# A change to a kernel

A Trainium2 kernel in Tile for eight cores. Each change is traced through the code before it is run; then its result is given, and at the end why.

## The inputs

From the reference program:

~~~python
D_MODEL = 1024
BATCH = 1
SEQ = 256
DEPTH = 2
GRID_W = 64
CTX_LEN = 256
CHUNK = 128
Q_BLOCK = 128
ROPE_THETA = 10000.0
EPS = 1e-6
A_GROUPS = 4
A_GROUP_DIM = 128
A_WIDTH = A_GROUPS * A_GROUP_DIM
B_HEADS = 4
B_KV_HEADS = 2
B_HEAD_DIM = 128
B_Q_WIDTH = B_HEADS * B_HEAD_DIM
B_KV_WIDTH = B_KV_HEADS * B_HEAD_DIM
AB_IN_WIDTH = 2 * A_WIDTH + B_Q_WIDTH + 2 * B_KV_WIDTH
AB_OUT_WIDTH = A_WIDTH + B_Q_WIDTH
C_HEADS = 8
C_Q_RANK = 384
C_KV_RANK = 256
C_NOPE = 128
C_ROPE = 64
C_V = 128
D_FF = 2816
N_EXPERTS = 8
TOP_K = 2
D_FF_EXPERT = 3584
kernel_name = 'hybrid_gmlp_gqa_mla_moe_diffusion_trunk'
~~~

The reference program's inputs, by name, type and shape, before any split over the cores:

~~~text
x: bfloat16 [1, 256, 1024]
c: bfloat16 [1, 1024]
ctx: bfloat16 [1, 256, 1024]
c_ctx: bfloat16 [1024]
ada_w: bfloat16 [2, 1024, 6144]
ada_b: bfloat16 [2, 6144]
g_pre_mix: bfloat16 [2, 1024]
g_post_mix: bfloat16 [2, 1024]
g_pre_ffn: bfloat16 [2, 1024]
g_post_ffn: bfloat16 [2, 1024]
ab_w_in: bfloat16 [1, 1024, 2048]
a_norm_g: bfloat16 [1, 512]
a_ws: bfloat16 [1, 4, 128, 128]
a_bs: bfloat16 [1, 4, 128]
b_qnorm_g: bfloat16 [1, 128]
b_knorm_g: bfloat16 [1, 128]
ab_w_out: bfloat16 [1, 1024, 1024]
ffn_w_in: bfloat16 [1, 1024, 5632]
ffn_w_out: bfloat16 [1, 2816, 1024]
mla_w_dq: bfloat16 [1, 1024, 384]
mla_qnorm_g: bfloat16 [1, 384]
mla_w_uq: bfloat16 [1, 384, 1536]
mla_w_dkv: bfloat16 [1, 1024, 320]
mla_kvnorm_g: bfloat16 [1, 256]
mla_w_ukv: bfloat16 [1, 256, 2048]
mla_w_o: bfloat16 [1, 1024, 1024]
moe_router: bfloat16 [1, 1024, 8]
moe_w_in: bfloat16 [1, 8, 1024, 7168]
moe_w_out: bfloat16 [1, 8, 3584, 1024]
~~~

## The kernel

This version passes the check below. Parts that the changes do not touch are left out, as marked.

~~~python
import numpy as np
import concourse.bass as bass
import concourse.tile as tile
from concourse import mybir
ACT = mybir.ActivationFunctionType
ALU = mybir.AluOpType
AX = mybir.AxisListType
F16, BF, F32 = mybir.dt.float16, mybir.dt.bfloat16, mybir.dt.float32
G = [list(range(8))]
EPS = 1e-6
ALL8 = ("core_a", "core_b", "hbm")
def input_shard_spec():
    return {
        "ada_w": (None, None, ALL8),
        "ada_b": (None, ALL8),
        "ffn_w_out": (None, ALL8, None),
        "mla_w_uq": (None, None, ALL8),
        "mla_w_ukv": (None, None, ALL8),
        "moe_w_in": (None, ALL8, None, None),
        "moe_w_out": (None, ALL8, None, None),
    }
def _rope(rot_dim):
    row = np.repeat(np.arange(4, dtype=np.float32), 64)
    col = np.tile(np.arange(64, dtype=np.float32), 4)
    nf = rot_dim // 4
    inv = (np.float32(10000.0) ** (-np.arange(nf, dtype=np.float32) / np.float32(nf))).astype(np.float32)
    ang = np.stack([row[:, None] * inv, col[:, None] * inv], axis=1)
    ang = np.broadcast_to(ang[:, :, None, :], (256, 2, 2, nf)).reshape(256, rot_dim)
    return np.cos(ang).astype(np.float32), np.sin(ang).astype(np.float32)
def kernel(tc, ins, outs):
    nc = tc.nc
    V, S, P, T = nc.vector, nc.scalar, nc.gpsimd, nc.tensor
    dma = nc.sync.dma_start
    out = outs[0]
    consts = np.zeros((128, 512), np.float32)
    consts[:, 0:128] = np.eye(128)
    consts[:, 128:256] = np.triu(np.ones((128, 128)), 1)
    consts[:, 256:384] = np.arange(128)[None, :]
    consts[:, 384:512] = 1.0
    cos_b, sin_b = _rope(128)
    sgn = np.ones((2, 2, 32), np.float32)
    sgn[:, 0] = -1
    rtab = np.concatenate([cos_b, sin_b * sgn.reshape(1, 128)], axis=1)
    cos_c, sin_c = _rope(64)
    pos = np.array([s * 128 + r * 16 + i for r in range(8) for s in range(2) for i in range(16)])
    ctab = np.stack([cos_c[pos].T, sin_c[pos].T], axis=1)
    c_dram = nc.inline_tensor(consts, name="c_consts")
    r_dram = nc.inline_tensor(np.ascontiguousarray(rtab), name="c_rtab")
    m_dram = nc.inline_tensor(np.ascontiguousarray(ctab), name="c_ctab")
    e_dram = nc.inline_tensor(np.eye(8, dtype=np.float32), name="c_eye8")
    pid = nc.sync.partition_id()
    s_ = pid % 2
    o_ = 1 - s_
    g_ = pid // 2
    kv_ = pid // 4
    POOL_BYTES = 202 * 1024
    LNEXP, GELU, SILU = "natural_log_exp_and_others", "gelu_apprx_tanh_and_others", "silu_and_others"
    last_fn = [None]
    NOSYNC = mybir.DependencyInfo(mybir.DependencyClass.NoSync, mybir.DependencyReason.DATA)
    def behind(x):
        if last_fn[0] is not None:
            tc.add_manual_dep(x.ins, last_fn[0], NOSYNC, reason="act order")
        last_fn[0] = x.ins.name
        return x
    def load_set(name):
        tc.keep_in_program_order(behind(S.preload_act_table_set(name)))
    def fn(*a, **k):
        return behind(S.activation(*a, **k))
    load_set(LNEXP)
    with (
        tc.sbuf_pool(name="big", bufs=1) as big,
        tc.psum_pool(name="ps", bufs=8) as pp,
        tc.sbuf_pool(name="tmp", bufs=1) as tmp,
    ):
        live = []
        ph_ = [0]
        pending = []
        def phase(n):
            ph_[0] = n
            while pending and pending[0][0] <= n:
                pending.pop(0)[1]()
        def later(n, dst, src):
            pending.append((n, lambda: dma(out=dst, in_=src)))
        def t_(shape, dt, name, a=None, e=None):
            a = ph_[0] if a is None else a
            e = a + 1 if e is None else e
            n = 1
            for d in shape[1:]:
                n *= d
            n = (n * (4 if dt == F32 else 2) + 63) // 64 * 64
            off = 0
            for o, m in sorted((o, m) for o, m, x, y in live if x <= e and a <= y):
                if o - off >= n:
                    break
                off = max(off, o + m)
            assert off + n <= POOL_BYTES, (name, off + n, a, e)
            live.append((off, n, a, e))
            return big.tile(shape, dt, name=name, offset=off)
        def bank(dt=F32, cols=None):
            return pp.tile([128, cols or (512 if dt == F32 else 1024)], dt, name="bank", tag="b")
        def exch(dst, src, pat, stream, kind):
            with tc.collective(replica_groups=G, shared_outs=[dst[:]], sems=1, stream=stream) as cc:
                (r,) = cc.sems
                inc = cc.remote_dma_broadcast_einops(dst[:], src[:], remote_sem=r, **{kind: pat})
                cc.wait_inc(r, inc, acquire=[dst[:]])
        ada = [t_([128, 8, 768], BF, "ada0", 0, 1), t_([128, 8, 768], BF, "ada1", 0, 5)]
        xt = t_([128, 4, 1024], BF, "xt", 0, 0)
# ... lines 108 to 116 left out
        wdkv = t_([128, 8, 320], BF, "wdkv", 2, 6)
        wo = t_([128, 8, 1024], BF, "wo", 5, 7)
        wuq = t_([128, 3, 192], BF, "wuq", 2, 6)
        wukv = t_([128, 2, 256], BF, "wukv", 2, 6)
        cc2 = t_([128, 2, 8], BF, "cc2")
        dma(out=cc2[:, 0, :], in_=ins["c"][0].rearrange("(p k) -> p k", k=8))
        dma(out=cc2[:, 1, :], in_=ins["c_ctx"].rearrange("(p k) -> p k", k=8))
        ada_src = [ins["ada_w"][l].rearrange("(p k) n -> p k n", k=8) for l in range(2)]
        for q in range(4):
            dma(out=ada[0][:, 2 * q:2 * q + 2, :], in_=ada_src[0][:, 2 * q:2 * q + 2, :])
        cst = t_([128, 512], F32, "cst", 0, 9)
        dma(out=cst[:], in_=c_dram[:, :])
        vecs = t_([128, 128], BF, "vecs", 0, 0)
        P.memset(vecs[:], 0.0)
        for n, nm in enumerate(("g_pre_mix", "g_post_mix", "g_pre_ffn", "g_post_ffn")):
            P.dma_start(out=vecs[16 * n:16 * n + 16, :], in_=ins[nm].rearrange("l (t p) -> (l t) p", p=128))
        P.dma_start(out=vecs[64:76, :], in_=ins["ada_b"].rearrange("l (t p) -> (l t) p", p=128))
        P.dma_start(out=vecs[76:79, :], in_=ins["mla_qnorm_g"].rearrange("l (t p) -> (l t) p", p=128))
        P.dma_start(out=vecs[79:81, :], in_=ins["mla_kvnorm_g"].rearrange("l (t p) -> (l t) p", p=128))
        xl, xc = ins["x"][0], ins["ctx"][0]
        for n, (src, h) in enumerate(((xl, s_), (xc, s_), (xl, o_), (xc, o_))):
            dma(out=xt[:, n, :], in_=src[bass.ds(h * 128, 128), :])
        xo = t_([64, 1024], BF, "xo")
        for n in range(4):
            src = xl if n < 2 else xc
            dma(out=xo[16 * n:16 * n + 16, :], in_=src[bass.ds(pid * 16 + (n % 2) * 128, 16), :])
        wab = ins["ab_w_in"][0].rearrange("(k p) n -> p k n", p=128)
        for n, off in enumerate((1024 + g_ * 128, 1536 + kv_ * 128, 1792 + kv_ * 128, 512 + g_ * 128, g_ * 128)):
            dma(out=wmix[:, :, n * 128:(n + 1) * 128], in_=wab[:, :, bass.ds(off, 128)])
        rt = t_([128, 2, 256], F32, "rt", 0, 1)
        dma(out=rt[:, 0, :], in_=r_dram[bass.ds(s_ * 128, 128), :])
        dma(out=rt[:, 1, :], in_=r_dram[bass.ds(o_ * 128, 128), :])
        gb = t_([128, 3, 128], BF, "gb", 0, 2)
        dma(out=gb[:, 0, :], in_=ins["b_qnorm_g"][0].partition_broadcast(128))
        dma(out=gb[:, 1, :], in_=ins["b_knorm_g"][0].partition_broadcast(128))
        dma(out=gb[:, 2, :], in_=ins["a_norm_g"][0][bass.ds(g_ * 128, 128)].partition_broadcast(128))
        wsr = t_([128, 128], BF, "wsr", 0, 0)
        dma(out=wsr[:], in_=ins["a_ws"][0][bass.ds(g_, 1), :, :].rearrange("a i j -> (a i) j"))
        bsr = t_([1, 128], BF, "bsr", 0, 2)
        dma(out=bsr[:], in_=ins["a_bs"][0][bass.ds(g_, 1), :])
        ct = t_([64, 2, 256], F32, "ct", 0, 6)
        dma(out=ct[:], in_=m_dram[:, :, :])
        cto = t_([64, 2, 32], F32, "cto", 0, 6)
        dma(out=cto[:], in_=m_dram[:, :, bass.ds(pid * 32, 32)])
        sel = t_([128, 8], F32, "sel", 0, 8)
        dma(out=sel[:], in_=e_dram[bass.ds(pid, 1), :].rearrange("a b -> (a b)").partition_broadcast(128))
        wo_src = ins["ab_w_out"][0].rearrange("(k p) n -> p k n", p=128)
        for q in range(4):
            dma(out=wout[:, 2 * q:2 * q + 2, :], in_=wo_src[:, 2 * q:2 * q + 2, :])
        fsrc = ins["ffn_w_in"][0].rearrange("(k p) n -> p k n", p=128)
        for h in range(2):
            for q in range(2):
                dma(out=fwi[:, 4 * q:4 * q + 4, h, :], in_=fsrc[:, 4 * q:4 * q + 4, bass.ds(pid * 352 + h * 2816, 352)])
        dma(out=fwo[:, 0:2, :], in_=ins["ffn_w_out"][0][0:256, :].rearrange("(k p) n -> p k n", p=128))
        dma(out=fwo[0:96, 2, :], in_=ins["ffn_w_out"][0][256:352, :])
        for q in range(4):
            dma(out=ada[1][:, 2 * q:2 * q + 2, :], in_=ada_src[1][:, 2 * q:2 * q + 2, :])
        rtr = t_([128, 8, 8], BF, "rtr", 0, 7)
        dma(out=rtr[:], in_=ins["moe_router"][0].rearrange("(k p) n -> p k n", p=128))
        later(2, wdkv[:], ins["mla_w_dkv"][0].rearrange("(k p) n -> p k n", p=128))
        later(2, wdq[:], ins["mla_w_dq"][0].rearrange("(k p) n -> p k n", p=128))
        later(2, wuq[:], ins["mla_w_uq"][0].rearrange("(k p) n -> p k n", p=128))
        later(2, wukv[:], ins["mla_w_ukv"][0].rearrange("(k p) n -> p k n", p=128))
        mwi = {}
        mis = ins["moe_w_in"][0, 0].rearrange("(k p) n -> p k n", p=128)
        wos = ins["mla_w_o"][0].rearrange("(k p) n -> p k n", p=128)
        for n, q in enumerate((0, 2, 1, 3)):
            a_ = (2, 2, 4, 5)[n]
            if n == 3:
                for h in range(4):
                    later(5, wo[:, 2 * h:2 * h + 2, :], wos[:, 2 * h:2 * h + 2, :])
            for k in range(8):
                t = t_([128, 1792], BF, "mwi%d_%d" % (q, k), a_, 8.3 if n < 2 else 8.6)
                mwi[q, k] = t
                later(a_, t[:], mis[:, k, q * 1792:(q + 1) * 1792])
        mwo = []
        mos = ins["moe_w_out"][0, 0].rearrange("(f p) n -> p f n", p=128)
        for q in range(14):
            a_ = 7 if q < 2 else 8 if q < 7 else 8.5
            t = t_([128, 2, 1024], BF, "mwo%d" % q, a_, 8.8)
            mwo.append(t)
            later(a_, t[:], mos[:, 2 * q:2 * q + 2, :])
        id32, ut, iota, on32 = cst[:, 0:128], cst[:, 128:256], cst[:, 256:384], cst[:, 384:512]
        idb = t_([128, 128], BF, "idb", 0, 9)
        idh = t_([128, 128], F16, "idh", 0, 9)
        onb = t_([128, 128], BF, "onb", 0, 9)
        utb = t_([128, 128], BF, "utb", 0, 9)
        V.tensor_copy(idb[:], id32)
        V.tensor_copy(idh[:], id32)
        V.tensor_copy(onb[:], on32)
        V.tensor_copy(utb[:], ut)
        epst = t_([128, 1], F32, "epst", 0, 9)
        V.memset(epst[:], EPS)
        def bc(ap, n):
            return ap.unsqueeze(len(ap.shape)).to_broadcast(list(ap.shape) + [n])
        def bcm(ap, n):
            return ap.unsqueeze(1).to_broadcast([ap.shape[0], n] + list(ap.shape[1:]))
        def rstd_of(dst, src, n):
            fn(dst, src, ACT.Ln, bias=epst[0:dst.shape[0], :], scale=1.0 / n)
            fn(dst, dst, ACT.Exp, scale=-0.5)
        cf = t_([128, 2, 8], F32, "cf")
        ce = t_([128, 2, 8], F32, "ce")
        V.tensor_copy(cf[:], cc2[:])
        fn(ce[:], cf[:], ACT.Exp, scale=-1.0)
        V.tensor_scalar(ce[:], ce[:], 1.0, None, ALU.add)
        V.reciprocal(ce[:], ce[:])
        V.tensor_tensor(ce[:], cf[:], ce[:], ALU.mult)
        act = t_([128, 8, 4], F16, "act", 0, 5)
        ce_v = ce[:].rearrange("p l k -> p k l")
        V.tensor_copy(act[:, :, 0:2], ce_v)
        V.tensor_tensor(act[:, :, 2:4], ce_v, act[:, :, 0:2], ALU.subtract)
        pv = bank(BF)
        T.transpose(pv[:, 0:128], vecs[:], idb[:])
        vT = t_([128, 128], F32, "vT", 0, 9)
        V.tensor_copy(vT[:], pv[:, 0:128])
        mall, A1, A2, GG1, GG2 = [], [], [], [], []
        def ada_stage(l):
            pa = bank()
            for k in range(8):
# ... lines 236 to 269 left out
        for k in range(8):
            sq = tmp.tile([128, 512], BF, name="sq", bufs=2)
# ... lines 272 to 286 left out
        CG = t_([128, 6, 128], F32, "CG", 0, 2)
        SG = t_([128, 3, 128], F32, "SG", 0, 2)
# ... lines 289 to 321 left out
        QK = t_([128, 6, 128], F32, "QK", e=2)
# ... lines 323 to 358 left out
        S.copy(kT[:].rearrange("p a b -> p (a b)"), pk[:])
        def softmax(ps, n, scale, tag):
            mx = t_([128, 1], F32, "mx" + tag)
            sm = t_([128, 1], F32, "sm" + tag)
            pf = t_([128, n], F32, "pf" + tag, e=ph_[0])
            ph = t_([128, n], F16, "ph" + tag, e=ph_[0])
            V.tensor_reduce(mx[:], ps, AX.X, ALU.max)
            V.tensor_scalar(mx[:], mx[:], -scale, None, ALU.mult)
            fn(pf[:], ps, ACT.Exp, bias=mx[:], scale=scale, accum_out=sm[:])
            V.reciprocal(sm[:], sm[:])
            V.tensor_scalar(ph[:], pf[:], sm[:], None, ALU.mult)
            return ph
        def pv_of(ph, n, vtiles, dst):
            pt = bank(F16)
            nb = n // 128
            for b in range(nb):
                T.transpose(pt[:, b * 128:(b + 1) * 128], ph[:, b * 128:(b + 1) * 128], idh[:])
            pT = tmp.tile([128, 512], F16, name="pT", bufs=2)
            V.tensor_copy(pT[:, 0:n], pt[:, 0:n])
            for b in range(nb):
                T.matmul(dst, lhsT=vtiles[b], rhs=pT[:, b * 128:(b + 1) * 128], start=(b == 0), stop=(b == nb - 1), skip_group_check=True)
# ... lines 380 to 406 left out
        def post(py, nt, nl, xr, gg, a2, b2, tag, last=False):
            nn = 8 * nt
            sq = tmp.tile([128, 512], BF, name="sq", bufs=2)
            S.activation(sq[:, 0:nn], py[:, 0:nn], ACT.Square)
            ps = bank()
            for k in range(8):
                T.matmul(ps[:, 0:nt], lhsT=onb[:], rhs=sq[:, k * nt:(k + 1) * nt], start=(k == 0), stop=(k == 7))
            r = t_([128, nt], F32, "r" + tag)
            rstd_of(r[:], ps[:, 0:nt], 1024)
            y = t_([128, 8, nt], F32, "y" + tag)
            V.tensor_tensor(y[:], py[:, 0:nn].rearrange("p (k t) -> p k t", t=nt), bcm(r[:], 8), ALU.mult)
            tl = nt // nl
            def v16(ap):
                return ap.rearrange("p k (l t) -> p (k l) t", t=tl)
            def cv(ap):
                return bc(ap[:, :, 0:nl].rearrange("p k l -> p (k l)") if nl == 2 else ap[:, :, 0], tl)
            V.tensor_tensor(v16(y[:]), v16(y[:]), cv(gg), ALU.mult)
            V.tensor_tensor(xr, xr, y[:], ALU.add)
            if last:
                return None
            sq = tmp.tile([128, 512], BF, name="sq", bufs=2)
            S.activation(sq[:, 0:nn].rearrange("p (k t) -> p k t", t=nt), xr, ACT.Square)
            ps = bank()
            for k in range(8):
                T.matmul(ps[:, 0:nt], lhsT=onb[:], rhs=sq[:, k * nt:(k + 1) * nt], start=(k == 0), stop=(k == 7))
            r2 = t_([128, nt], F32, "r2" + tag)
            rstd_of(r2[:], ps[:, 0:nt], 1024)
            V.tensor_tensor(y[:], xr, bcm(r2[:], 8), ALU.mult)
            V.tensor_tensor(v16(y[:]), v16(y[:]), cv(a2), ALU.mult)
            return y, v16(y[:]), cv(b2), v16
        py = bank()
# ... lines 438 to 453 left out
        for k in range(8):
            for m in range(3):
                for h, pb in ((0, pg), (1, pu2)):
                    T.matmul(pb[m][0:msz[m], :], lhsT=fwi[:, k, h, m * 128:m * 128 + msz[m]], rhs=fv[:, :, k, :], start=(k == 0), stop=(k == 7))
        hid = t_([128, 3, 512], F16, "hid")
        def swiglu(dst, g, u, n, w):
            e = tmp.tile([128, 512], F32, name="sge", bufs=2)
            fn(e[0:n, 0:w], g, ACT.Silu)
            V.tensor_tensor(dst, e[0:n, 0:w], u, ALU.mult)
        for m in range(3):
            swiglu(hid[0:msz[m], m, :], pg[m][0:msz[m], :], pu2[m][0:msz[m], :], msz[m], 512)
        ysrc = t_([128, 8, 8, 64], F16, "ysrc")
        for dt in range(8):
            pb = bank()
            for m in range(3):
                T.matmul(pb[:], lhsT=fwo[0:msz[m], m, dt * 128:(dt + 1) * 128], rhs=hid[0:msz[m], m, :], start=(m == 0), stop=(m == 2))
            (S.copy if dt % 2 else V.tensor_copy)(ysrc[:, :, dt, :], pb[:].rearrange("p (s t) -> p s t", t=64))
        load_set(LNEXP)
        phase(5)
        yr = t_([128, 8, 512], F16, "yr")
        exch(yr, ysrc[:].rearrange("p s k t -> p s (k t)"), "R p S f -> S p R f", "a2a2", "rearrange")
        py = bank()
        for r in range(8):
            T.matmul(py[:], lhsT=idh[:], rhs=yr[:, r, :], start=(r == 0), stop=(r == 7))
        ada_stage(1)
        y, yv, bv, v16 = post(py, 64, 2, xres[:], GG2[0], A1[1], mall[1][0], "p1")
        h1 = t_([128, 8, 64], F16, "h1")
        V.tensor_tensor(v16(h1[:]), yv, bv, ALU.add)
        phase(6)
        wrk = t_([128, 8, 64], BF, "wrk", 4, 6)
        wrq = t_([128, 3, 64], BF, "wrq", 4, 6)
        for (dstw, srcw, K) in ((wrk, wdkv[:, :, 256:320], 8), (wrq, wuq[:, :, 128:192], 3)):
            dv = dstw[:].rearrange("p k (a b f) -> p k a b f", a=2, b=2)
            sv_ = srcw.rearrange("p k (a b f) -> p k a b f", a=2, b=2)
            for a in range(2):
                P.tensor_scalar(dv[:, :, a, 0, :], sv_[:, :, a, 1, :], -1.0, None, ALU.mult)
                P.tensor_copy(dv[:, :, a, 1, :], sv_[:, :, a, 0, :])
        pc = bank()
        first = [True]
        def mm(dst, lhsT, rhs, stop):
            T.matmul(dst, lhsT=lhsT, rhs=rhs, start=first[0], stop=stop, skip_group_check=True)
            first[0] = False
        for j in range(2):
            for k in range(8):
# ... lines 498 to 502 left out
        for k in range(8):
            T.matmul(pr[0:64, 0:64], lhsT=wdkv[:, k, 256:320], rhs=h1[:, k, :], start=(k == 0), stop=(k == 7), skip_group_check=True)
        for k in range(8):
            T.matmul(pr[0:64, 64:96], lhsT=wrk[:, k, :], rhs=h1[:, k, 0:32], start=False, stop=(k == 7), skip_group_check=True)
        sc = t_([128, 224], BF, "sc")
        S.activation(sc[:], pc[:, 0:224], ACT.Square)
        pn = bank()
        for j in range(2):
            T.matmul(pn[:, 0:64], lhsT=onb[:], rhs=sc[:, j * 64:(j + 1) * 64], start=(j == 0), stop=False, skip_group_check=True)
        for j in range(3):
            T.matmul(pn[:, 64:96], lhsT=onb[:], rhs=sc[:, 128 + j * 32:160 + j * 32], start=False, stop=(j == 2), skip_group_check=True)
        rn = t_([128, 96], F32, "rn")
        rstd_of(rn[:, 0:64], pn[:, 0:64], 256)
# ... lines 516 to 555 left out
        vv = t_([128, 4, 128], F16, "vv")
        S.copy(vv[:].rearrange("p a b -> p (a b)"), pvv[:])
        SC1 = 192.0 ** -0.5
        os_ = t_([128, 256], F16, "os")
        for qt in range(2):
            psc = bank()
            T.matmul(psc[:], lhsT=qn[:, qt * 128:(qt + 1) * 128], rhs=kn[:], start=True, stop=False)
            T.matmul(psc[:], lhsT=qrh[:, qt * 128:(qt + 1) * 128], rhs=kva[0:64, :, 224:288], start=False, stop=True)
            ph = softmax(psc[:], 512, SC1, "c%d" % qt)
            pov = bank()
            pv_of(ph, 512, [vv[:, b, :] for b in range(4)], pov[:, 0:128])
            S.copy(os_[:, qt * 128:(qt + 1) * 128], pov[:, 0:128])
        phase(7)
        r3 = t_([128, 8, 32], F16, "r3")
        exch(r3, os_[:].rearrange("p (s t) -> p s t", t=32), "R p S f -> S p R f", "a2a3", "rearrange")
        py = bank()
        for dt in range(8):
            for kk in range(8):
                T.matmul(py[:, dt * 32:(dt + 1) * 32], lhsT=wo[:, kk, dt * 128:(dt + 1) * 128], rhs=r3[:, kk, :],
                         start=(dt == 0 and kk == 0), stop=(kk == 7), skip_group_check=True)
        xl_ = t_([128, 8, 32], F32, "xl_", e=9)
        P.tensor_copy(xl_[:], xres[:, :, 0:32])
        y, yv, bv, v16 = post(py, 32, 1, xl_[:], GG1[1], A2[1], mall[1][3], "p2")
        f3 = t_([128, 8, 32], F32, "f3")
        V.tensor_tensor(v16(f3[:]), yv, bv, ALU.add)
        f3h = t_([128, 8, 32], F16, "f3h")
        V.tensor_copy(f3h[:], f3[:])
        rtf = t_([128, 8, 8], F32, "rtf", 4, 7)
        P.tensor_copy(rtf[:], rtr[:])
        plg = bank()
        for s in range(2):
            for k in range(8):
                T.matmul(plg[0:16, s * 8:(s + 1) * 8], lhsT=f3[:, k, s * 16:(s + 1) * 16], rhs=rtf[:, k, :], start=(s == 0 and k == 0), stop=(k == 7), skip_group_check=True)
        ft = t_([16, 2, 1032], F16, "ft")
        ptk = [bank(F16), bank(F16)]
        for s in range(2):
            for k in range(8):
                T.transpose(ptk[s][0:16, k * 128:(k + 1) * 128], f3h[:, k, s * 16:(s + 1) * 16], idh[:])
        S.copy(ft[:, 0, 0:1024], ptk[0][0:16, :])
        V.tensor_copy(ft[:, 1, 0:1024], ptk[1][0:16, :])
        lg = t_([16, 2, 8], F32, "lg")
        V.tensor_copy(lg[:], plg[0:16, 0:16].rearrange("p (s e) -> p s e", e=8))
        for s in range(2):
            m8 = t_([16, 8], F32, "m8_%d" % s)
            V.max(m8[:], lg[:, s, :])
            nm = t_([16, 1], F32, "nm%d" % s)
            V.tensor_scalar(nm[:], m8[:, 0:1], -1.0, None, ALU.mult)
            ex = t_([16, 8], F32, "ex%d" % s)
            fn(ex[:], lg[:, s, :], ACT.Exp, bias=nm[:])
            e2 = t_([16, 1], F32, "e2_%d" % s)
            fn(e2[:], m8[:, 1:2], ACT.Exp, bias=nm[:])
            V.tensor_scalar(e2[:], e2[:], 1.0, None, ALU.add)
            V.reciprocal(e2[:], e2[:])
            V.tensor_scalar(ex[:], ex[:], e2[:], None, ALU.mult)
            gt = ft[:, s, 1024:1032]
            V.scalar_tensor_tensor(gt, lg[:, s, :], m8[:, 1:2], ex[:], ALU.is_ge, ALU.mult)
        load_set(SILU)
        phase(8)
        fg = t_([128, 2, 1032], F16, "fg", e=8.2)
        exch(fg, ft, "R i s f -> S (R i) s f", "ag4", "repeat")
        gts = t_([128, 2, 8], F32, "gts")
        V.tensor_tensor(gts[:], fg[:, :, 1024:1032], bcm(sel[:], 2), ALU.mult)
        gate = t_([128, 2], F32, "gate")
        V.tensor_reduce(gate[:], gts[:], AX.X, ALU.add)
        msk = t_([128, 2], F32, "msk")
        V.tensor_scalar(msk[:], gate[:], 0.0, None, ALU.is_gt)
        mskb = t_([128, 2], BF, "mskb")
        V.tensor_copy(mskb[:], msk[:])
        ppos = bank()
        T.matmul(ppos[:, 0:2], lhsT=utb[:], rhs=mskb[:], start=True, stop=False, skip_group_check=True)
        T.matmul(ppos[:, 1:2], lhsT=onb[:], rhs=mskb[:, 0:1], start=False, stop=True, skip_group_check=True)
        posn = t_([128, 2], F32, "posn")
        V.tensor_copy(posn[:], ppos[:, 0:2])
        ms = t_([128, 8, 256], F16, "ms", 8.7, 9)
        def moe_pass(tag, base):
            Pm = t_([128, 2, 128], F16, "Pm" + tag)
            Pg = t_([128, 2, 128], F16, "Pg" + tag)
            ps_ = posn
            for s in range(2):
                V.tensor_scalar(Pm[:, s, :], iota, ps_[:, s:s + 1], msk[:, s:s + 1], ALU.is_equal, ALU.mult)
                V.tensor_scalar(Pg[:, s, :], Pm[:, s, :], gate[:, s:s + 1], None, ALU.mult)
            xe = t_([128, 8, 128], F16, "xe" + tag)
            for h in range(2):
                px = bank()
                for d4 in range(4):
                    dt = h * 4 + d4
                    for s in range(2):
                        T.matmul(px[:, d4 * 128:(d4 + 1) * 128], lhsT=fg[:, s, dt * 128:(dt + 1) * 128], rhs=Pm[:, s, :],
                                 start=(d4 == 0 and s == 0), stop=(s == 1), skip_group_check=True)
                (S.copy if h else V.tensor_copy)(xe[:, h * 4:h * 4 + 4, :].rearrange("p a b -> p (a b)"), px[:])
            pgt = bank(F16)
            for s in range(2):
                T.transpose(pgt[:, s * 128:(s + 1) * 128], Pg[:, s, :], idh[:])
            PgT = t_([128, 256], F16, "PgT" + tag)
            V.tensor_copy(PgT[:], pgt[:, 0:256])
            hT = t_([128, 28, 128], F16, "hT" + tag)
            for b in range(7):
                if b == 4:
                    phase(8.5)
                pgx, pux = bank(), bank()
                for j4 in range(4):
                    j = b * 4 + j4
                    for h, pb in ((0, pgx), (2, pux)):
                        for k in range(8):
                            T.matmul(pb[:, j4 * 128:(j4 + 1) * 128], lhsT=mwi[h + j // 14, k][:, (j % 14) * 128:(j % 14 + 1) * 128], rhs=xe[:, k, :],
                                     start=(j4 == 0 and k == 0), stop=(k == 7), skip_group_check=True)
                swiglu(hT[:, b * 4:b * 4 + 4, :].rearrange("p a b -> p (a b)"), pgx[:], pux[:], 128, 512)
            load_set(LNEXP)
            phase(8.7)
            pe = [bank(), bank()]
            for f in range(28):
                for h in range(2):
                    T.matmul(pe[h][:], lhsT=hT[:, f, :], rhs=mwo[f // 2][:, f % 2, h * 512:(h + 1) * 512], start=(f == 0), stop=(f == 27))
            ye = t_([128, 1024], F16, "ye" + tag, 8.7, 9)
            S.copy(ye[:, 0:512], pe[0][:])
            V.tensor_copy(ye[:, 512:1024], pe[1][:])
            rhs = PgT[:].rearrange("p (s r i) -> p r s i", s=2, i=16)
            for h in range(4):
                pcb = bank()
                for d2 in range(2):
                    dt = h * 2 + d2
                    T.matmul(pcb[:, d2 * 256:(d2 + 1) * 256], lhsT=ye[:, dt * 128:(dt + 1) * 128], rhs=rhs, start=(d2 == 0), stop=True, skip_group_check=True)
                for d2 in range(2):
                    dt = h * 2 + d2
                    (S.copy if d2 else V.tensor_copy)(ms[:, :, dt * 32:(dt + 1) * 32], pcb[:, d2 * 256:(d2 + 1) * 256].rearrange("p (s t) -> p s t", t=32))
        moe_pass("a", 0)
        phase(9)
        mr = t_([128, 8, 256], F16, "mr")
        exch(mr, ms, "R p S f -> S p R f", "a2a4", "rearrange")
        py = bank()
        for r in range(8):
            T.matmul(py[:, 0:256], lhsT=idh[:], rhs=mr[:, r, :], start=(r == 0), stop=(r == 7))
        post(py, 32, 1, xl_[:], GG2[1], None, None, "p3", last=True)
        xb = t_([128, 8, 32], BF, "xb")
        V.tensor_copy(xb[:], xl_[:])
        ot = t_([16, 2, 1024], BF, "ot")
        ptk = [bank(BF), bank(BF)]
        for s in range(2):
            for k in range(8):
                T.transpose(ptk[s][0:16, k * 128:(k + 1) * 128], xb[:, k, s * 16:(s + 1) * 16], idb[:])
        S.copy(ot[:, 0, :], ptk[0][0:16, :])
        V.tensor_copy(ot[:, 1, :], ptk[1][0:16, :])
        og = t_([128, 2, 1024], BF, "og")
        exch(og, ot, "R i s f -> S (R i) s f", "ag5", "repeat")
        dma(out=out[0].rearrange("(s p) d -> p s d", p=128), in_=og[:])
~~~

## The check

Each version is built for the chip and then run in the instruction-level simulator with its race detector on. The run must end, and the outputs must be finite and agree with the reference within bounds. A version can fail by a data race, a semaphore race, a deadlock, NaN or inf, wrong values, a read of memory that it has not written, or a refusal by the build. The simulator fills memory that was never written with NaN and refuses most reads of bytes that still belong to an earlier tile. Tile gives a tile its slot at its first write; tiles of one tag take their slots in the order in which the code first writes them, while other ready work may be reordered; a deadlock over slots is found when the kernel is built.

## Change 1, to the kernel above

~~~diff
--- before.py
+++ after.py
@@ -1,3 +1,4 @@
+from contextlib import ExitStack
 import numpy as np
 import concourse.bass as bass
 import concourse.tile as tile
@@ -16,8 +17,8 @@
         "ffn_w_out": (None, ALL8, None),
         "mla_w_uq": (None, None, ALL8),
         "mla_w_ukv": (None, None, ALL8),
-        "moe_w_in": (None, ALL8, None, None),
-        "moe_w_out": (None, ALL8, None, None),
+        "moe_w_in": (None, "core_a", None, None),
+        "moe_w_out": (None, "core_a", ("core_b", "hbm"), None),
     }
 def _rope(rot_dim):
     row = np.repeat(np.arange(4, dtype=np.float32), 64)
@@ -35,7 +36,6 @@
     consts = np.zeros((128, 512), np.float32)
     consts[:, 0:128] = np.eye(128)
     consts[:, 128:256] = np.triu(np.ones((128, 128)), 1)
-    consts[:, 256:384] = np.arange(128)[None, :]
     consts[:, 384:512] = 1.0
     cos_b, sin_b = _rope(128)
     sgn = np.ones((2, 2, 32), np.float32)
@@ -47,7 +47,8 @@
     c_dram = nc.inline_tensor(consts, name="c_consts")
     r_dram = nc.inline_tensor(np.ascontiguousarray(rtab), name="c_rtab")
     m_dram = nc.inline_tensor(np.ascontiguousarray(ctab), name="c_ctab")
-    e_dram = nc.inline_tensor(np.eye(8, dtype=np.float32), name="c_eye8")
+    i_dram = nc.inline_tensor(np.ascontiguousarray(np.broadcast_to(np.arange(1, 257, dtype=np.float32), (128, 256))), name="c_iota")
+    e_dram = nc.inline_tensor(np.repeat(np.arange(8, dtype=np.float32).reshape(2, 4), 4, axis=0), name="c_mine")
     pid = nc.sync.partition_id()
     s_ = pid % 2
     o_ = 1 - s_
@@ -69,9 +70,11 @@
     load_set(LNEXP)
     with (
         tc.sbuf_pool(name="big", bufs=1) as big,
-        tc.psum_pool(name="ps", bufs=8) as pp,
         tc.sbuf_pool(name="tmp", bufs=1) as tmp,
+        ExitStack() as late,
     ):
+        early = ExitStack()
+        psum = [early.enter_context(tc.psum_pool(name="ps", bufs=8))]
         live = []
         ph_ = [0]
         pending = []
@@ -97,7 +100,7 @@
             live.append((off, n, a, e))
             return big.tile(shape, dt, name=name, offset=off)
         def bank(dt=F32, cols=None):
-            return pp.tile([128, cols or (512 if dt == F32 else 1024)], dt, name="bank", tag="b")
+            return psum[-1].tile([128, cols or (512 if dt == F32 else 1024)], dt, name="bank", tag="b", bufs=8 if len(psum) == 1 else 2)
         def exch(dst, src, pat, stream, kind):
             with tc.collective(replica_groups=G, shared_outs=[dst[:]], sems=1, stream=stream) as cc:
                 (r,) = cc.sems
@@ -158,8 +161,6 @@
         dma(out=ct[:], in_=m_dram[:, :, :])
         cto = t_([64, 2, 32], F32, "cto", 0, 6)
         dma(out=cto[:], in_=m_dram[:, :, bass.ds(pid * 32, 32)])
-        sel = t_([128, 8], F32, "sel", 0, 8)
-        dma(out=sel[:], in_=e_dram[bass.ds(pid, 1), :].rearrange("a b -> (a b)").partition_broadcast(128))
         wo_src = ins["ab_w_out"][0].rearrange("(k p) n -> p k n", p=128)
         for q in range(4):
             dma(out=wout[:, 2 * q:2 * q + 2, :], in_=wo_src[:, 2 * q:2 * q + 2, :])
@@ -177,26 +178,32 @@
         later(2, wdq[:], ins["mla_w_dq"][0].rearrange("(k p) n -> p k n", p=128))
         later(2, wuq[:], ins["mla_w_uq"][0].rearrange("(k p) n -> p k n", p=128))
         later(2, wukv[:], ins["mla_w_ukv"][0].rearrange("(k p) n -> p k n", p=128))
-        mwi = {}
-        mis = ins["moe_w_in"][0, 0].rearrange("(k p) n -> p k n", p=128)
         wos = ins["mla_w_o"][0].rearrange("(k p) n -> p k n", p=128)
-        for n, q in enumerate((0, 2, 1, 3)):
-            a_ = (2, 2, 4, 5)[n]
-            if n == 3:
-                for h in range(4):
-                    later(5, wo[:, 2 * h:2 * h + 2, :], wos[:, 2 * h:2 * h + 2, :])
-            for k in range(8):
-                t = t_([128, 1792], BF, "mwi%d_%d" % (q, k), a_, 8.3 if n < 2 else 8.6)
-                mwi[q, k] = t
-                later(a_, t[:], mis[:, k, q * 1792:(q + 1) * 1792])
-        mwo = []
-        mos = ins["moe_w_out"][0, 0].rearrange("(f p) n -> p f n", p=128)
-        for q in range(14):
-            a_ = 7 if q < 2 else 8 if q < 7 else 8.5
-            t = t_([128, 2, 1024], BF, "mwo%d" % q, a_, 8.8)
-            mwo.append(t)
-            later(a_, t[:], mos[:, 2 * q:2 * q + 2, :])
-        id32, ut, iota, on32 = cst[:, 0:128], cst[:, 128:256], cst[:, 256:384], cst[:, 384:512]
+        wi0, wi1, wi2, wo2 = [], [], [], []
+        fq = pid % 4
+        for h in range(4):
+            later(5, wo[:, 2 * h:2 * h + 2, :], wos[:, 2 * h:2 * h + 2, :])
+        for (lst, n0, nf, ph_e, when) in ((wi0, 0, 256, 8.3, (2, 2, 2, 2)), (wi1, 256, 256, 8.4, (2, 2, 2, 4)), (wi2, 512, 384, 8.6, (4, 4, 5, 5))):
+            for e in range(4):
+                a_ = when[e]
+                lst.append(t_([128, 8, 2, nf], BF, "wi%d_%d" % (n0, e), a_, ph_e))
+                es = ins["moe_w_in"][0, e].rearrange("(k p) n -> p k n", p=128)
+                for k4 in range(2):
+                    for h in range(2):
+                        later(a_, lst[e][:, k4 * 4:k4 * 4 + 4, h, :], es[:, k4 * 4:k4 * 4 + 4, bass.ds(fq * 896 + (h * 3584 + n0), nf)])
+        for e in range(4):
+            a_ = (8, 8.35, 8.35, 8.5)[e]
+            wo2.append(t_([128, 7, 1024], BF, "wob%d" % e, a_, 8.9))
+            es = ins["moe_w_out"][0, e].rearrange("(f p) n -> p f n", p=128)
+            for f0, f1 in ((0, 4), (4, 7)):
+                later(a_, wo2[e][:, f0:f1, :], es[:, f0:f1, :])
+        pending.sort(key=lambda x: x[0])
+        id32, ut, on32 = cst[:, 0:128], cst[:, 128:256], cst[:, 384:512]
+        i256 = t_([128, 256], F32, "i256", 4, 6)
+        later(4, i256[:], i_dram[:, :])
+        iota = t_([128, 256], F16, "iota", 4, 9)
+        mine = t_([128, 4], F32, "mine", 4, 8)
+        later(4, mine[:], e_dram[bass.ds(pid, 1), :].rearrange("a b -> (a b)").partition_broadcast(128))
         idb = t_([128, 128], BF, "idb", 0, 9)
         idh = t_([128, 128], F16, "idh", 0, 9)
         onb = t_([128, 128], BF, "onb", 0, 9)
@@ -479,6 +486,7 @@
         y, yv, bv, v16 = post(py, 64, 2, xres[:], GG2[0], A1[1], mall[1][0], "p1")
         h1 = t_([128, 8, 64], F16, "h1")
         V.tensor_tensor(v16(h1[:]), yv, bv, ALU.add)
+        P.tensor_copy(iota[:], i256[:])
         phase(6)
         wrk = t_([128, 8, 64], BF, "wrk", 4, 6)
         wrq = t_([128, 3, 64], BF, "wrq", 4, 6)
@@ -586,7 +594,7 @@
         for s in range(2):
             for k in range(8):
                 T.matmul(plg[0:16, s * 8:(s + 1) * 8], lhsT=f3[:, k, s * 16:(s + 1) * 16], rhs=rtf[:, k, :], start=(s == 0 and k == 0), stop=(k == 7), skip_group_check=True)
-        ft = t_([16, 2, 1032], F16, "ft")
+        ft = t_([16, 2, 1028], F16, "ft")
         ptk = [bank(F16), bank(F16)]
         for s in range(2):
             for k in range(8):
@@ -595,90 +603,141 @@
         V.tensor_copy(ft[:, 1, 0:1024], ptk[1][0:16, :])
         lg = t_([16, 2, 8], F32, "lg")
         V.tensor_copy(lg[:], plg[0:16, 0:16].rearrange("p (s e) -> p s e", e=8))
+        m8 = t_([16, 2, 8], F32, "m8")
+        i8 = t_([16, 2, 8], mybir.dt.uint32, "i8")
         for s in range(2):
-            m8 = t_([16, 8], F32, "m8_%d" % s)
-            V.max(m8[:], lg[:, s, :])
-            nm = t_([16, 1], F32, "nm%d" % s)
-            V.tensor_scalar(nm[:], m8[:, 0:1], -1.0, None, ALU.mult)
-            ex = t_([16, 8], F32, "ex%d" % s)
-            fn(ex[:], lg[:, s, :], ACT.Exp, bias=nm[:])
-            e2 = t_([16, 1], F32, "e2_%d" % s)
-            fn(e2[:], m8[:, 1:2], ACT.Exp, bias=nm[:])
-            V.tensor_scalar(e2[:], e2[:], 1.0, None, ALU.add)
-            V.reciprocal(e2[:], e2[:])
-            V.tensor_scalar(ex[:], ex[:], e2[:], None, ALU.mult)
-            gt = ft[:, s, 1024:1032]
-            V.scalar_tensor_tensor(gt, lg[:, s, :], m8[:, 1:2], ex[:], ALU.is_ge, ALU.mult)
+            V.max_with_indices(m8[:, s, :], i8[:, s, :], lg[:, s, :])
+        V.tensor_copy(ft[:, :, 1024:1026], i8[:, :, 0:2])
+        ex = t_([16, 2, 2], F32, "ex")
+        V.tensor_tensor(ex[:, :, 0:1], m8[:, :, 1:2], m8[:, :, 0:1], ALU.subtract)
+        fn(ex[:, :, 0:1], ex[:, :, 0:1], ACT.Exp)
+        V.tensor_scalar(ex[:, :, 1:2], ex[:, :, 0:1], 1.0, None, ALU.add)
+        V.reciprocal(ex[:, :, 1:2], ex[:, :, 1:2])
+        V.tensor_copy(ft[:, :, 1026:1027], ex[:, :, 1:2])
+        V.tensor_tensor(ft[:, :, 1027:1028], ex[:, :, 0:1], ex[:, :, 1:2], ALU.mult)
         load_set(SILU)
         phase(8)
-        fg = t_([128, 2, 1032], F16, "fg", e=8.2)
+        fg = t_([128, 2, 1028], F16, "fg", e=8.2)
         exch(fg, ft, "R i s f -> S (R i) s f", "ag4", "repeat")
-        gts = t_([128, 2, 8], F32, "gts")
-        V.tensor_tensor(gts[:], fg[:, :, 1024:1032], bcm(sel[:], 2), ALU.mult)
-        gate = t_([128, 2], F32, "gate")
-        V.tensor_reduce(gate[:], gts[:], AX.X, ALU.add)
-        msk = t_([128, 2], F32, "msk")
-        V.tensor_scalar(msk[:], gate[:], 0.0, None, ALU.is_gt)
-        mskb = t_([128, 2], BF, "mskb")
-        V.tensor_copy(mskb[:], msk[:])
+        phase(8.1)
+        early.close()
+        psum.append(late.enter_context(tc.psum_pool(name="ps2", bufs=1)))
+        wide = [psum[-1].tile([128, 1024], F32, name="wide%d" % i) for i in range(3)]
+        for i in range(3):
+            V.memset(wide[i][:], 0.0)
+        turn = [0]
+        def e4(ap):
+            return ap.rearrange("p (e n) -> p e n", n=256)
+        oh = t_([128, 2, 2, 4], F32, "oh")
+        gsel = t_([128, 2, 2, 4], F32, "gsel")
+        V.tensor_tensor(oh[:], fg[:, :, 1024:1026].unsqueeze(3).to_broadcast([128, 2, 2, 4]),
+                        mine[:].unsqueeze(1).unsqueeze(1).to_broadcast([128, 2, 2, 4]), ALU.is_equal)
+        M = t_([128, 2, 4], BF, "M")
+        V.tensor_tensor(M[:], oh[:, :, 0, :], oh[:, :, 1, :], ALU.add)
+        M2 = t_([128, 4], BF, "M2")
+        V.tensor_tensor(M2[:], M[:, 0, :], M[:, 1, :], ALU.add)
         ppos = bank()
-        T.matmul(ppos[:, 0:2], lhsT=utb[:], rhs=mskb[:], start=True, stop=False, skip_group_check=True)
-        T.matmul(ppos[:, 1:2], lhsT=onb[:], rhs=mskb[:, 0:1], start=False, stop=True, skip_group_check=True)
-        posn = t_([128, 2], F32, "posn")
-        V.tensor_copy(posn[:], ppos[:, 0:2])
+        T.matmul(ppos[:, 8:12], lhsT=onb[:], rhs=M2[:], start=True, stop=True, skip_group_check=True)
+        T.matmul(ppos[:, 4:8], lhsT=onb[:], rhs=M[:, 0, :], start=False, stop=False, skip_group_check=True)
+        T.matmul(ppos[:, 0:8], lhsT=utb[:], rhs=M[:].rearrange("p a b -> p (a b)"), start=False, stop=True, skip_group_check=True)
+        tabi = t_([1, 8], mybir.dt.int32, "tabi", e=9)
+        V.tensor_scalar(tabi[:, 0:4], ppos[0:1, 8:12], 1.0, 256.0, ALU.max, ALU.min)
+        V.tensor_reduce(tabi[:, 4:5], ppos[0:1, 8:12], AX.X, ALU.max)
+        _, cnts = nc.values_load_multi_w_load_instructions(
+            tabi[0:1, 0:4], engines=[T.engine], min_val=1, max_val=256,
+            skip_runtime_bounds_check_because="the min and max that write the table clamp it")
+        shp = [T.shape_register(e) for e in range(4)]
+        for e in range(4):
+            T.move_shape([shp[e]], [[(1, cnts[e])]])
+        pos = t_([128, 2, 4], F32, "pos")
+        V.scalar_tensor_tensor(pos[:], ppos[:, 0:8].rearrange("p (s e) -> p s e", e=4), 1.0, M[:], ALU.add, ALU.mult)
+        Pm = t_([128, 2, 4, 256], BF, "Pm", e=8.2)
+        Pg = t_([128, 2, 4, 256], F16, "Pg", e=8.9)
+        xe = t_([128, 8, 1024], BF, "xe", e=8.6)
+        hid2 = t_([128, 7, 1024], BF, "hid2", e=8.9)
+        for s in range(2):
+            for e in range(4):
+                V.tensor_scalar(Pm[:, s, e, :], iota[:], pos[:, s, e:e + 1], None, ALU.is_equal)
+        P.tensor_tensor(gsel[:], oh[:], fg[:, :, 1026:1028].unsqueeze(3).to_broadcast([128, 2, 2, 4]), ALU.mult)
+        gt = t_([128, 2, 4], F32, "gt")
+        P.tensor_tensor(gt[:], gsel[:, :, 0, :], gsel[:, :, 1, :], ALU.add)
+        for s in range(2):
+            for e in range(4):
+                P.tensor_scalar(Pg[:, s, e, :], Pm[:, s, e, :], gt[:, s, e:e + 1], None, ALU.mult)
+        def dyn(ps, e, w, rhs, start, stop):
+            T.matmul(ps[0:w.shape[1], e * 256:(e + 1) * 256].shape_from_register(shp[e]), lhsT=w,
+                     rhs=rhs[:, e * 256:(e + 1) * 256].shape_from_register(shp[e]),
+                     start=start and e % 2 == 0, stop=stop, skip_group_check=True)
+        def wide_tile():
+            turn[0] += 1
+            return wide[turn[0] % 3]
+        for dt in range(8):
+            px = wide_tile()
+            for e in range(4):
+                for s in range(2):
+                    dyn(px, e, fg[:, s, dt * 128:(dt + 1) * 128], Pm[:, s, :, :].rearrange("p e n -> p (e n)"), s == 0, s == 1)
+            (S.copy if dt % 2 else V.tensor_copy)(xe[:, dt, :], px[:])
+        PgT = t_([128, 4, 256], F16, "PgT", 8.5, 9)
+        def flip(chunk, dst):
+            pgt = bank(F16)
+            for e in range(4):
+                for s in range(2):
+                    T.transpose(pgt[:, e * 256 + s * 128:e * 256 + s * 128 + 128], Pg[:, s, e, chunk * 128:(chunk + 1) * 128], idh[:])
+            V.tensor_copy(dst[:].rearrange("p q t -> p (q t)"), pgt[:])
+        def win(ws, h, f):
+            ps = wide_tile()
+            for k in range(8):
+                for e in range(4):
+                    dyn(ps, e, ws[e][:, k, h, f * 128:(f + 1) * 128], xe[:, k, :], k == 0, k == 7)
+            return ps
+        sgs = [t_([128, 1024], BF, "sg%d" % i, 8.1, 8.9) for i in range(2)]
+        for f in range(7):
+            ws, fl = (wi0, f) if f < 2 else (wi1, f - 2) if f < 4 else (wi2, f - 4)
+            if f in (2, 4):
+                phase(8.35 if f == 2 else 8.5)
+            pg_ = win(ws, 0, fl)
+            fn(sgs[f % 2][:], pg_[:], ACT.Silu)
+            pu_ = win(ws, 1, fl)
+            V.tensor_tensor(hid2[:, f, :], sgs[f % 2][:], pu_[:], ALU.mult)
+            if f == 4:
+                flip(0, PgT)
+        load_set(LNEXP)
+        phase(8.7)
         ms = t_([128, 8, 256], F16, "ms", 8.7, 9)
-        def moe_pass(tag, base):
-            Pm = t_([128, 2, 128], F16, "Pm" + tag)
-            Pg = t_([128, 2, 128], F16, "Pg" + tag)
-            ps_ = posn
-            for s in range(2):
-                V.tensor_scalar(Pm[:, s, :], iota, ps_[:, s:s + 1], msk[:, s:s + 1], ALU.is_equal, ALU.mult)
-                V.tensor_scalar(Pg[:, s, :], Pm[:, s, :], gate[:, s:s + 1], None, ALU.mult)
-            xe = t_([128, 8, 128], F16, "xe" + tag)
-            for h in range(2):
-                px = bank()
-                for d4 in range(4):
-                    dt = h * 4 + d4
-                    for s in range(2):
-                        T.matmul(px[:, d4 * 128:(d4 + 1) * 128], lhsT=fg[:, s, dt * 128:(dt + 1) * 128], rhs=Pm[:, s, :],
-                                 start=(d4 == 0 and s == 0), stop=(s == 1), skip_group_check=True)
-                (S.copy if h else V.tensor_copy)(xe[:, h * 4:h * 4 + 4, :].rearrange("p a b -> p (a b)"), px[:])
-            pgt = bank(F16)
-            for s in range(2):
-                T.transpose(pgt[:, s * 128:(s + 1) * 128], Pg[:, s, :], idh[:])
-            PgT = t_([128, 256], F16, "PgT" + tag)
-            V.tensor_copy(PgT[:], pgt[:, 0:256])
-            hT = t_([128, 28, 128], F16, "hT" + tag)
-            for b in range(7):
-                if b == 4:
-                    phase(8.5)
-                pgx, pux = bank(), bank()
-                for j4 in range(4):
-                    j = b * 4 + j4
-                    for h, pb in ((0, pgx), (2, pux)):
-                        for k in range(8):
-                            T.matmul(pb[:, j4 * 128:(j4 + 1) * 128], lhsT=mwi[h + j // 14, k][:, (j % 14) * 128:(j % 14 + 1) * 128], rhs=xe[:, k, :],
-                                     start=(j4 == 0 and k == 0), stop=(k == 7), skip_group_check=True)
-                swiglu(hT[:, b * 4:b * 4 + 4, :].rearrange("p a b -> p (a b)"), pgx[:], pux[:], 128, 512)
-            load_set(LNEXP)
-            phase(8.7)
-            pe = [bank(), bank()]
-            for f in range(28):
-                for h in range(2):
-                    T.matmul(pe[h][:], lhsT=hT[:, f, :], rhs=mwo[f // 2][:, f % 2, h * 512:(h + 1) * 512], start=(f == 0), stop=(f == 27))
-            ye = t_([128, 1024], F16, "ye" + tag, 8.7, 9)
-            S.copy(ye[:, 0:512], pe[0][:])
-            V.tensor_copy(ye[:, 512:1024], pe[1][:])
-            rhs = PgT[:].rearrange("p (s r i) -> p r s i", s=2, i=16)
-            for h in range(4):
-                pcb = bank()
-                for d2 in range(2):
-                    dt = h * 2 + d2
-                    T.matmul(pcb[:, d2 * 256:(d2 + 1) * 256], lhsT=ye[:, dt * 128:(dt + 1) * 128], rhs=rhs, start=(d2 == 0), stop=True, skip_group_check=True)
-                for d2 in range(2):
-                    dt = h * 2 + d2
-                    (S.copy if d2 else V.tensor_copy)(ms[:, :, dt * 32:(dt + 1) * 32], pcb[:, d2 * 256:(d2 + 1) * 256].rearrange("p (s t) -> p s t", t=32))
-        moe_pass("a", 0)
+        ya = t_([128, 8, 4, 256], F16, "ya", 8.7, 9)
+        yT = [t_([128, 512], F16, "yT%d" % i, 8.7, 9) for i in range(2)]
+        def back(dt, chunk, PT):
+            i = dt % 2
+            pty = bank(F16)
+            for e in range(4):
+                T.transpose(pty[:, e * 128:(e + 1) * 128], ya[:, dt, e, chunk * 128:(chunk + 1) * 128], idh[:])
+            V.tensor_copy(yT[i][:], pty[:, 0:512])
+            pcb = bank()
+            for e in range(4):
+                T.matmul(pcb[:, 0:256], lhsT=yT[i][:, e * 128:(e + 1) * 128], rhs=PT[:, e, :].rearrange("p (s r i) -> p r s i", s=2, i=16),
+                         start=(e == 0), stop=(e == 3))
+            dst = ms[:, :, dt * 32:(dt + 1) * 32]
+            src = pcb[:, 0:256].rearrange("p (s t) -> p s t", t=32)
+            if chunk:
+                V.tensor_tensor(dst, src, dst, ALU.add)
+            else:
+                V.tensor_copy(dst, src)
+        for dt in range(8):
+            ps = wide_tile()
+            for f in range(7):
+                for e in range(4):
+                    dyn(ps, e, wo2[e][:, f, dt * 128:(dt + 1) * 128], hid2[:, f, :], f == 0, f == 6)
+            S.copy(ya[:, dt, :, :].rearrange("p e n -> p (e n)"), ps[:])
+            if dt:
+                back(dt - 1, 0, PgT)
+        back(7, 0, PgT)
+        PgT1 = t_([128, 4, 256], F16, "PgT1", 8.7, 9)
+        most = nc.values_load(tabi[0:1, 4:5], engines=[T.engine, V.engine], min_val=0, max_val=512,
+                              skip_runtime_bounds_check_because="a count of at most 512 tokens")
+        with tc.If(most > 128):
+            flip(1, PgT1)
+            for dt in range(8):
+                back(dt, 1, PgT1)
         phase(9)
         mr = t_([128, 8, 256], F16, "mr")
         exch(mr, ms, "R p S f -> S p R f", "a2a4", "rearrange")
~~~

### Trace

1. Hunks in the diff's order.
 - `ExitStack` is imported.
 - `moe_w_in` is sharded by `core_a` on experts, and `moe_w_out` also by `("core_b", "hbm")` on the hidden rows.
 - The arange columns of `consts` go. `i_dram` (128 by 256, values 1 to 256) and a new `e_dram` (expert ids per core) appear.
 - The PSUM pool moves to `early`; `bank` uses `psum[-1]` with 8 or 2 slots of tag `b`.
 - `sel` and its DMA go.
 - `mwi`/`mwo` give way to `wi0`, `wi1`, `wi2`, `wo2`, their `later` loads, and a `pending.sort`. Then come `i256`, `iota` and `mine` with two more `later` calls.
 - `P.tensor_copy(iota[:], i256[:])` is added in phase 5.
 - `ft`/`fg` shrink to 1028 columns, and the router uses `max_with_indices`.
 - The expert pass is rewritten: three two-bank `wide` tiles, register shapes, `flip`, `back` and a `tc.If`.

2. Sharding. `e_dram` repeats rows [0..3] and [4..7] four times each, so row `pid` names the experts of half `pid // 4`. `fq = pid % 4` selects 896 of 3584 columns in `moe_w_in`, with offsets `fq * 896 + h * 3584 + n0`. For fq=3, h=1, n0=512, nf=384 the slice ends at 2688+4096+384 = 7168, exactly the row length. `moe_w_out` per core is 4 experts of 896 rows, which is 7 blocks of 128. The indices agree if `core_a` is the high bit of the core number, as the table assumes.

3. Weight space. `wi0` and `wi1` take 4 × 8192 B each and `wi2` 4 × 12288 B, 114688 B in all; the old 32 tiles of 3584 B give the same. `wo2` is 4 × 14336 = 57344 B, equal to 14 × 4096. The whole total cannot be formed because several `t_` calls are left out. `t_` counts 2 bytes for the integer tiles: `i8` needs 64 B and receives 64, while `tabi` needs 32 B and receives 64.

4. Is the load queue still served in time? The mechanism is:
 `while pending and pending[0][0] <= n:` / `pending.pop(0)[1]()`
 It looks only at the head, so an entry behind a later-phase entry is not reached. In the old code the calls came in phase order 2, 2, 4, 5, 7, 8, 8.5, so the head test sufficed. The new code first queues `wo` at 5 and then `wi0` at 2, and therefore adds `pending.sort(key=lambda x: x[0])`. Sorting is stable and the lambdas bind `dst` and `src` as parameters of `later`, so those entries are sound.

5. What is queued after the sort? The lines following it are:
 `i256 = t_([128, 256], F32, "i256", 4, 6)` and `later(4, i256[:], i_dram[:, :])`, then `later(4, mine[:], ...)`.
 Both append to the end. The tail of the list is `wo2[0]` twice at 8, `wo2[1]` and `wo2[2]` twice each at 8.35, `wo2[3]` twice at 8.5, then `i256` at 4 and `mine` at 4. No printed line sorts again or issues either DMA directly.

6. Running the queue by hand. Reaching phase 2 takes the entries of 2. Reaching 4 takes `wi1[3]`, `wi2[0]` and `wi2[1]`; the head is then a 5, and 5 <= 4 is false. `phase(5)` takes `wo`, `wi2[2]` and `wi2[3]`; the head is then (8, `wo2[0]`), and the loop stops. `phase(6)` and `phase(7)` take nothing. `phase(8)` takes two entries, and `phase(8.1)` stops at 8.35. `phase(8.35)`, called at f=2, takes four. `phase(8.5)`, at f=4, takes the two of `wo2[3]` and only then the two entries marked 4. So the loads of `i256` and `mine` are first issued in the middle of the expert loop.

7. Who reads them earlier? `P.tensor_copy(iota[:], i256[:])` stands just before `phase(6)`, long before any write to `i256`. `mine` is read by `V.tensor_tensor(oh[:], ..., mine[:]..., ALU.is_equal)` after `phase(8.1)`, again before its DMA. Tile orders a read after writes already traced; a write traced later becomes a write after the read and cannot supply it. A tile also obtains its slot only at its first write, so `i256` has no contents of its own at the copy. Regions left out cannot be inspected, but the printed queue calls and phase calls leave no other writer under these names.

8. Could the bytes be harmless leftovers? They belong to whatever earlier tile used that offset, or were never written and hold NaN. Both cases are refused as reads. Neither yields 1 to 256. The late write to `i256` at 8.5 would additionally land in an offset reserved only up to phase 6.

9. Remaining places: PSUM. Each `wide` tile is 4096 B, two banks; three make 6, and tag `b` with 2 slots makes 8. In `win`, k=0, e=0 starts and clears bank 0's bits, e=1 writes without start onto clear bits, and e=2 starts the second bank. k=3 adds everywhere and k=7 ends. The Trainium skill's PSUM page says that `first_mm` clears bits over the whole bank but not data, so columns beyond the count keep the `V.memset` zeros. Counts are fixed per e, so those columns stay zero.

10. `ppos`: columns 8:12 start, 4:8 overwrite clear bits, and the `utb` matmul overwrites 0:4 and adds in 4:8. This gives ranks with the first half's totals added to the second. The rank plus 1, times `M`, matches 1 to 256 and leaves 0 unmatched. Counts are clamped to at least 1; an empty expert gets one zero column. With `mine` valid this would compute properly.

11. Lifetimes. `wi0` ends at 8.3 and is last used at f=1, before `phase(8.35)`; `wi1` ends at 8.4 and is last used at f=3, before `phase(8.5)`. `Pm` and `fg` (8.2) are last read in the `xe` loop. `Pg` (8.9) is read in the `tc.If`, before phase 9. GpSimd's new operations read `Pm`, `gt`, `oh` and `fg`, all SBUF, which fits the skill's rule that GpSimd has no PSUM access.

12. Weighing. The queue fault does not depend on schedule, data or core: `i256` is read in phase 5 and its only load is issued at 8.5. The same fault on `mine` comes second. The forecast is a read of unwritten memory or of bytes owned by another tile, met first at the `iota` copy. A refusal while building over an unallocated tile would be the same fault seen earlier; NaN downstream is a weaker alternative.

Verdict before the run: it reads memory that it has not written, or goes out of bounds (chance of passing: 3 in 100).

### Result

The version read memory that it had not written, or went out of bounds.

~~~text
concourse.bass_interp.WorkerFailure: Worker process crashed during simulation: 1 (exit code 1), 2 (exit code 1), 3 (exit code 1), 4 (exit code 1), 5 (exit code 1), 6 (exit code 1), 7 (exit code 1), 8 (exit code 1)
Worker 1 raised RuntimeError: Attempt to read data for sbuf tensor i256_201 (id: 49) accessed memory that's potentially conflicting with
- pfb0_591 (line 101, id: 92)
(The other workers' errors are in this exception's `raised`, and on stderr.)
~~~

## Trying a fix

Steps 5 to 7 found this: `i256_201` (id 49) is read by the `iota` copy before its load is issued, and its bytes are still held by `pfb0_591` (id 92). The sort must follow both `later(4, ...)` calls. `mine`, read after `phase(8.1)`, also needs its reservation extended from 8 to 8.1.

~~~diff
--- before.py
+++ after.py
@@ -198,11 +198,11 @@
             for f0, f1 in ((0, 4), (4, 7)):
                 later(a_, wo2[e][:, f0:f1, :], es[:, f0:f1, :])
-        pending.sort(key=lambda x: x[0])
         id32, ut, on32 = cst[:, 0:128], cst[:, 128:256], cst[:, 384:512]
         i256 = t_([128, 256], F32, "i256", 4, 6)
         later(4, i256[:], i_dram[:, :])
         iota = t_([128, 256], F16, "iota", 4, 9)
-        mine = t_([128, 4], F32, "mine", 4, 8)
+        mine = t_([128, 4], F32, "mine", 4, 8.1)
         later(4, mine[:], e_dram[bass.ds(pid, 1), :].rearrange("a b -> (a b)").partition_broadcast(128))
+        pending.sort(key=lambda x: x[0])
         idb = t_([128, 128], BF, "idb", 0, 9)
         idh = t_([128, 128], F16, "idh", 0, 9)
~~~

After the moved sort both entries of 4 stand before those of 5, so they are issued by `phase(5)` at the latest, ahead of both readers. The longer reservation keeps 64 bytes of `mine` away from `oh`; it may move later offsets, but space seems ample. The expert pass has not yet run, so its register shapes, the `tc.If` or the two-slot `bank` may hide a second fault. Passing is more likely than not. Chance of passing: 66 in 100.

The patched version passed the check.

The pass confirms that the order of the queue was the fault; the patched version was not run on a chip. The patch cures it and gives up nothing of the change but the bytes of `mine` until 8.1. "The sort must follow both `later(4, ...)` calls" is too strict: issuing both DMAs directly after `phase(4)` would do. "also needs its reservation extended" is unproven: `t_` allowed an overlap with `oh`.

## Why change 1 failed

The deciding rule, that most reads of bytes which still belong to an earlier tile are refused, comes from the check's text and the message. Before the change the printed `later` calls came in phase order, so the head test in `phase` sufficed. By the code the values would be wrong on a chip too: `iota` would hold other bytes than 1 to 256 and the selection matrix would be wrong (not run).

The trace in hindsight. Steps 5 to 7 decided it, and the result confirms the refused read that step 8 expected.

Step 2's "row `pid` names the experts of half `pid // 4`" holds: recounted, `np.repeat(..., 4, axis=0)` gives rows 0 to 3 as [0..3] and 4 to 7 as [4..7]. Step 3's 114688 and 57344 bytes hold, as does step 6's queue run.

Step 8's "Both cases are refused as reads" goes further than the check's text. The check's text fails a version for either read, but it says "refuses" only of bytes that still belong to an earlier tile; memory that was never written is filled with NaN.

Step 11 lists lifetimes but leaves out `mine`, which is reserved to 8 and read after `phase(8.1)`. Its list of what GpSimd's new operations read also leaves out `i256` and `gsel`; both are in SBUF, so its conclusion about PSUM stands.

The failing run did not test the lines of steps 9 to 11, and step 2's reading of `core_a` was an assumption. Apart from that reservation the patched version holds those lines unchanged, so its pass agrees with these steps.

To carry over. Where a queue is drained only from its head in phase order, check after a reordering or added entry that nothing is appended behind a later phase, and compare the phase that issues each load with its first reader.
